# A change to a kernel

A Trainium2 kernel in raw Bass. Each change is traced through the code before it is run; then its result is given, and at the end why.

## The inputs

From the reference program:

~~~python
D_MODEL = 1024
BATCH = 1
SEQ = 256
DEPTH = 2
D_MIX = D_MODEL
HEAD_DIM = 64
M_WIDTH = D_MIX // 2
M_HEAD_DIM = 128
M_HEADS = M_WIDTH // M_HEAD_DIM
M_CHUNK = 64
CONV_W = 4
B_WIDTH = D_MIX // 4
B_HEADS = B_WIDTH // HEAD_DIM
MOBA_BLOCK = 256
MOBA_TOPK = 3
N_WIDTH = D_MIX // 4
N_HEADS = N_WIDTH // HEAD_DIM
CMP_LEN = 32
CMP_STRIDE = 16
CMP_HIDDEN = 128
SEL_BLOCK = 64
SEL_TOPK = 16
WINDOW = 512
Q_BLOCK = 64
D_FF = 4 * D_MODEL
ROPE_THETA = 500000.0
ROT_DIM = HEAD_DIM // 4
NORM_EPS = 1e-6
NEG = -1e30
BIG = 1e9
SPLITS = ((M_WIDTH,) * 4 + (M_HEADS, M_HEADS)
          + (B_WIDTH,) * 3
          + (N_WIDTH,) + (HEAD_DIM,) * 6
          + (3 * N_HEADS,))
D_IN = sum(SPLITS)
SPLIT_POINTS = tuple(int(v) for v in np.cumsum(SPLITS)[:-1])
CHUNK = 64
Q_BLOCK_2 = 128
N_HEADS_DIFF = 4
DIFF_V_DIM = 2 * HEAD_DIM
N_HEADS_SB = 8
N_HEADS_FOX = 8
W_DIFF = N_HEADS_DIFF * DIFF_V_DIM
W_SB = N_HEADS_SB * HEAD_DIM
W_FOX = N_HEADS_FOX * HEAD_DIM
def setup_inputs(seed=0):
    out = dict(first_inputs(seed))
    for name, value in second_inputs(seed + 1).items():
        if name != "x":
            out[name + "_2"] = value
    return out
def setup_inputs(seed=0):
    import zlib
    import numpy as np
    out = dict(_drawn_inputs(seed))
    spreads = {}
    factors = {'m_norm': 4.388,
     'moba_qk_norm': 8.0,
     'nsa_q_norm': 8.0,
     'nsa_k_norm': 8.0,
     'cmp_pe': 8.0,
     'diff_subln_2': 7.181,
     'pre_norm_2': 2.988,
     'post_norm_2': 4.612}
    for name, (base, spread) in spreads.items():
        noise = np.random.default_rng([zlib.crc32(name.encode()), seed]).standard_normal(out[name].shape)
        drawn = base * np.exp(spread * noise) if base else spread * noise
        out[name] = __import__('jax').numpy.asarray(drawn.astype(out[name].dtype))
    for name, factor in factors.items():
        out[name] = (out[name] * factor).astype(out[name].dtype)
    return out
~~~

## The kernel

This version passes the check below. Parts that the changes do not touch are left out, as marked.

~~~python
from contextlib import ExitStack
import numpy as np
import concourse.bass as bass
from concourse import mybir
F32 = mybir.dt.float32
F32R = mybir.dt.float32r
BF16 = mybir.dt.bfloat16
ALU = mybir.AluOpType
ACT = mybir.ActivationFunctionType
AX = mybir.AxisListType
LOG_EXP = "natural_log_exp_and_others"
P = 128
T = 256
NT = T // P
D = 1024
KD = D // P
L = 2
# ... lines 18 to 23 left out
NC_CMP = 15
COLS1 = 3476
REST0 = 2048
RESTW = COLS1 - REST0
# ... lines 28 to 39 stand in the diff
PROJ1 = [4, 5, 6, 0, 1, 2, 3]
PROJ2 = list(range(12))
DVE_TURNED = 9
FEATURE1 = (0, 1)
FEATURE2 = (4, 5, 8, 9)
LAM_INIT = [0.8 - 0.6 * float(np.exp(-0.3 * l)) for l in range(L)]
C_ID, C_FREE, C_CAUSAL, C_CHUNK, C_STRICT, C_LE, C_RTRI, C_ONES, C_NONES = (128 * n for n in range(9))
# ... lines 47 to 51 left out
C_END = C_SUM4 + 16
# ... lines 53 to 76 left out
def hybrid_blocks(nc, x, w_in, b_if, conv_qk, m_norm, moba_qk_norm, nsa_q_norm, nsa_k_norm, cmp_pe,
                  cmp_w1, cmp_w2, w_out, norm_mix, norm_ffn, w_ff1, w_ff2, w_in_2, forget_bias_2,
                  diff_lambda_2, diff_subln_2, w_out_2, pre_norm_2, post_norm_2, consts, selector, out):
    bank_of, nth, at_unit, uses = {}, {}, {}, [0] * 8
    units, unit_no = [], {}
    counts = {"unit": 0}
    timeline = [[[] for _ in range(L)] for _ in range(2)]
    steps = None
    R_ROWS = [2 * l for l in range(L)] + [4 + l for l in range(L)]
    def use(key, bank):
        bank_of[key], nth[key] = bank, uses[bank]
        uses[bank] += 1
        at_unit[key] = len(units)
    def done(key):
        at_unit[key] = len(units)
    def unit(key, src, split=True, closes=None, lo_on="vector", place=True):
        if closes is None:
            counts["unit"] += 1
        unit_no[key] = len(units)
        units.append(dict(key=key, src=src, split=split, closes=closes, n_done=counts["unit"], lo_on=lo_on))
        if place:
            steps.append(key)
    def step(*key):
        steps.append(key)
# ... lines 101 to 103 left out
    def order_in_norm(n, i, u):
        return 2 * i + u if n == 5 else 2 * u + i
    def proj_unit(b, l, w, j, bp, q, cols, lo_on, place=True):
        n = min(512, cols - 512 * j)
        src = w[256 * q:256 * q + 256, 512 * j:512 * j + n].rearrange("(k p) c -> p k c", p=P)
# ... lines 109 to 115 left out
    def out_unit(name, w, f, first, last, place=True):
# ... lines 117 to 120 left out
    def tail(name, w, fs, n, order):
        first = len(units)
# ... lines 123 to 150 left out
    def stick_steps(l, h, stage):
# ... lines 152 to 156 left out
        elif stage == "V":
            if h % 4 == 0:
                use(("stick", l, "O", h // 4), 7)
            if h % 4 == 3:
                done(("stick", l, "O", h // 4))
        step("stick", l, stage, h)
    def single(bank, *key):
        use(key, bank)
        step(*key)
# ... lines 166 to 173 stand in the diff
        start = [13, 14, 15, 16] + list(range(18, 26))
        CONV_AT = {17: (0,), 18: (1,), 19: (2,), 20: (3, 4), 21: (5,), 22: (6,), 23: (7,)}
        def heads1(p):
            for stage, lag in (("V", 4), ("T", 2), ("E", 1), ("S", 0)):
                for h in range(12):
                    if stage == "V" and h > 8:
                        lag = 3
                    first = start[h - h % 2] if stage in ("E", "S") else start[h]
                    if first + lag == p:
                        head_steps(("att1", l), h, stage, 4)
# ... lines 184 to 187 left out
        for bp, j in enumerate(PROJ1):
            for q in range(4):
# ... lines 190 to 237 left out
                if p == 16:
                    single(2, "hidden", l)
                if p == 17:
                    single(3, "turn", l, 2)
                    single(2, "turn", l, 3)
                if p == 18:
                    single(2, "cmp_kv", l)
                    single(3, "turn", l, 5)
# ... lines 246 to 261 stand in the diff
                if p == 27:
                    m_scores(0, 2)
                    m_scores(1, 3)
                    m_scores(2, 4)
                    m_scores(3, 5)
                for c in CONV_AT.get(p, ()):
                    step("conv", l, c)
# ... lines 269 to 287 stand in the diff
                single(5, "mix_turn", 0, l, 1)
                if l == 0:
                    step("ff_params")
        tail(("out", 0, l), w_out[l], (1, 2, 3), 2 * l + 1, (0, 2, 1, 3))
        def ff1(t):
            for i in range(2):
                use(("ff1", l, t, i), 4 + 2 * (t % 2) + i)
# ... lines 295 to 304 left out
        def ff2(t):
# ... lines 306 to 313 left out
    for l in range(L):
        steps = timeline[1][l]
        if l > 0:
            norm_turn(5, 0, 0)
            norm_turn(5, 0, 1)
            first = len(units)
# ... lines 320 to 383 left out
    with ExitStack() as ctx:
        def sb(name, shape, dt=F32):
            return ctx.enter_context(nc.sbuf_tensor(name, shape, dt))
        def sem(name):
            return ctx.enter_context(nc.semaphore(name))
        bank = [ctx.enter_context(nc.psum_tensor(f"bank{b}", [P, 512], F32)) for b in range(8)]
        bank_filled = [sem(f"bank_filled{b}") for b in range(8)]
        bank_freed = [sem(f"bank_freed{b}") for b in range(8)]
# ... lines 392 to 394 left out
        h_hi = sb("h_hi", [P, KD, T], F32R)
        h_lo = sb("h_lo", [P, KD, T], F32R)
        const = sb("const", [P, C_END])
        sel = sb("sel", [STACK, 8 * P], F32R)
        masks = sb("masks", [P, 2 * P], BF16)
        x_sb = sb("x_sb", [P, NT, D])
# ... lines 401 to 406 stand in the diff
        vecs_at = nc.sbuf_base - 4 * 2 * 3072
        vec = vecs[:, 0:3072].rearrange("p (i s d) -> p i s d", i=NT, d=HD)
        vecT = vecs[:, 3072:6144].rearrange("p (s t) -> p s t", t=T)
# ... lines 410 to 412 left out
        bif = sb("bif", [P, L, 8])
        g_vec = sb("g_vec", [P, L, 6, HD])
# ... lines 415 to 433 left out
        o_tmp = sb("o_tmp", [P, 512])
        flag = sb("flag", [P, 2])
        sq_out = sb("sq_out", [P, P])
        r_row = sb("r_row", [P, T])
        at = [0]
# ... lines 439 to 490 left out
        y_diff = xn[:, :, 0:512].rearrange("p i (h d) -> p i h d", d=P)
        y_tmp = xn[:, :, 512:1024].rearrange("p i (h d) -> p i h d", d=P)
        mixT_hi = [exact("mixT_hi0", vecs_at, 3072, 4, T), exact("mixT_hi1", arena_at, 6144, 4, T), h_hi]
        mixT_lo = [exact("mixT_lo0", vecs_at, 4096, 4, T), exact("mixT_lo1", arena_at, 7168, 4, T), h_lo]
# ... lines 495 to 503 stand in the diff
        raw_arrived = [sem(f"raw_arrived{s}") for s in range(SLOTS)]
        unit_done = sem("unit_done")
        hi_ready = sem("hi_ready")
        lo_ready = {"vector": sem("lo_ready_vector"), "pool": sem("lo_ready_pool")}
        x_loaded = [sem(f"x_loaded{q}") for q in range(4)]
        prm_rows_loaded, post_loaded = sem("prm_rows_loaded"), sem("post_loaded")
        const_loaded, ident_loaded, gain_loaded = sem("const_loaded"), sem("ident_loaded"), sem("gain_loaded")
# ... lines 511 to 523 stand in the diff
        logf_ready, a_ready, m_ready = sem("logf_ready"), sem("a_ready"), sem("m_ready")
        conv_done, conv_silu = sem("conv_done"), sem("conv_silu")
        intra_exp, intra_masked = sem("intra_exp"), sem("intra_masked")
        stabilizer, hid_exp = sem("stabilizer"), sem("hid_exp")
        kc_ms, kc_rstd, kc_ready = sem("kc_ms"), sem("kc_rstd"), sem("kc_ready")
        cmp_shifted, cmp_exp, cmp_ready = sem("cmp_shifted"), sem("cmp_exp"), sem("cmp_ready")
        nsa_exp, o_gained = sem("nsa_exp"), sem("o_gained")
        exp_ready = sem("exp_ready")
        h_ms_ready, m_ms_ready, m_rstd_ready = sem("h_ms_ready"), sem("m_ms_ready"), sem("m_rstd_ready")
        diff_weights, diff_mixed = sem("diff_weights"), sem("diff_mixed")
        nsa_mixed, mlstm_mixed, fox_mixed = sem("nsa_mixed"), sem("mlstm_mixed"), sem("fox_mixed")
        u_hi_ready, u_ready = sem("u_hi_ready"), sem("u_ready")
        sel_ready = sem("sel_ready")
        lam_dots, lam_exp = sem("lam_dots"), sem("lam_exp")
        stick_log = sem("stick_log")
        y_sumsq, y_ms, y_rstd = sem("y_sumsq"), sem("y_ms"), sem("y_rstd")
        def filled(eng, key):
# ... lines 541 to 546 stand in the diff
                eng.wait_ge(unit_done, u["n_done"])
            else:
                filled(eng, u["closes"])
        def slot(store, u):
            n, k, c = unit_no[u["key"]], u["src"].shape[1], u["src"].shape[2]
# ... lines 552 to 573 left out
        def _(sp):
            def wide(a):
                return a.partition_broadcast(P)
            def load_parameters(n):
                if n == 3:
                    sp.dma_start(bif[:, :, :], wide(b_if)).then_inc(bif_loaded, 16)
                    sp.dma_start(const[:, C_ID + P:C_END], consts[:, C_ID + P:C_END]).then_inc(const_loaded, 16)
                elif n == 4:
                    sp.dma_start(prm_rows[0:64, 0:P], conv_qk.rearrange("l w (k p) -> (l w k) p", p=P)).then_inc(prm_rows_loaded, 16)
                    sp.dma_start(prm_rows[0:64, P:2 * P], cmp_pe.rearrange("l v (a b) d -> (l v a) (b d)", b=2))\
                        .then_inc(prm_rows_loaded, 16)
                elif n == 5:
                    sp.dma_start(mix[0:STACK, :, D:D + 512], selector.rearrange("h (i c) -> h i c", i=NT)).then_inc(selector_loaded, 16)
                    sp.dma_start(g_vec[:, :, 0:2, :], wide(moba_qk_norm)).then_inc(g_loaded, 16)
                elif n == 6:
                    sp.dma_start(g_vec[:, :, 2, :], wide(nsa_q_norm)).then_inc(g_loaded, 16)
                    sp.dma_start(g_vec[:, :, 3:6, :], wide(nsa_k_norm)).then_inc(g_loaded, 16)
                elif n == 10:
                    sp.dma_start(w2c[:, :, :, :], cmp_w2.rearrange("l v e d -> e l v d")).then_inc(w2c_loaded, 16)
                elif n == 12:
                    sp.dma_start(m_gain[:, :, :], wide(m_norm)).then_inc(m_gain_loaded, 16)
                elif n in (14, 15):
# ... lines 596 to 598 left out
                    sp.dma_start(f_bias[:, l:l + 1], forget_bias_2[l].unsqueeze(1)).then_inc(second_loaded, 16)
                elif n == 17:
                    sp.dma_start(lam_v[:, :, :, :], wide(diff_lambda_2)).then_inc(second_loaded, 16)
                elif n == 18:
                    sp.dma_start(sub_gain[:, :, :], wide(diff_subln_2)).then_inc(second_loaded, 16)
            def load_x(q):
                c = slice(q * 256, q * 256 + 256)
# ... lines 606 to 615 stand in the diff
                        w1 = cmp_w1[l, k // 2].rearrange("(h b a p) e -> h p b a e", p=P, a=4, b=2)[k % 2]
                        for b in range(2):
                            sp.dma_start(cmp_homes[k][:, b, :].rearrange("p (a e) -> p a e", e=P), w1[:, b]).then_inc(cmp_loaded[k], 16)
            load_x(0)
            for n, u in enumerate(units):
                if n >= SLOTS:
                    old = units[n - SLOTS]
                    if old["split"]:
                        sp.wait_ge(lo_ready[old["lo_on"]], old["n_lo"])
                    else:
                        released(sp, n - SLOTS)
                sp.dma_start(slot(raw, u), u["src"]).then_inc(raw_arrived[n % SLOTS], 16)
                if n < 3:
                    load_x(n + 1)
# ... lines 630 to 636 stand in the diff
        def _(pe):
            def open_bank(key):
                if nth[key]:
                    pe.wait_ge(bank_freed[bank_of[key]], nth[key])
                return bank[bank_of[key]]
            def close(mm, key):
                mm.then_inc(bank_filled[bank_of[key]], 1)
# ... lines 644 to 657 left out
            def features_there(n):
                def there(i, k):
                    if n == 0:
                        drained(pe, ("norm", 0, k // 2 % 2, k // 4))
# ... lines 662 to 673 stand in the diff
                    mm = exact_product(ps[:, 0:n], (h_hi[:, k, t], h_lo[:, k, t]), (hi[:, kk, :], lo[:, kk, :]),
                                       k == 0, k == KD - 1)
                return mm
            def token_unit(key, uses_of, q, there):
                for i in range(NT):
                    mm = token_products(key, uses_of, q, there, i)
# ... lines 680 to 698 left out
            def out_unit_products(key, name, hi_f, lo_f, first, last=False, accs=range(4)):
                hi, lo = weights(key)
                for a in accs:
                    i, half = divmod(a, 2)
# ... lines 703 to 715 left out
            def turn(key, src, chunks):
                ps = open_bank(key)
                for n, (k, i) in enumerate(chunks):
                    mm = pe.transpose(ps[:, n * P:(n + 1) * P], src[:, i, k * P:(k + 1) * P], ident)
                close(mm, key)
            def even_odd_tokens(l, key):
                for i in range(NT):
                    drained(pe, ("proj", 0, l, 6, i))
# ... lines 724 to 737 left out
            def head_inputs(kind, l, stage, h):
# ... lines 739 to 749 left out
                for key in inputs.get((kind, stage, h), []):
                    drained(pe, key)
                if (kind, stage, h) == ("fox", "S", 0):
                    pe.wait_ge(a_ready, l + 1)
            def score_pair(kind, l, h):
# ... lines 755 to 758 left out
                for lo, i in blocks:
                    cols = (i + 1) * P
# ... lines 761 to 765 left out
                if last == "bias":
                    for lo, i in blocks:
                        cols = (i + 1) * P
# ... lines 769 to 788 left out
            def head_stage(kind, l, stage, h):
# ... lines 790 to 806 left out
                else:
                    g, r = divmod(h, GROUPS[kind])
                    last = kind == "diff" or r == GROUPS[kind] - 1
                    drained(pe, (*name, "T", h))
# ... lines 811 to 815 left out
                    if last:
                        close(mm, (*name, "O", g))
            def turn_normed(s):
# ... lines 819 to 842 stand in the diff
            def factor_row(s):
                pe.wait_ge(diag_ready, R_ROWS.index(s[1]) + 1)
                ps = open_bank(s)
                for i in range(NT):
                    mm = pe.matmul(ps[:, i * P:(i + 1) * P], const[:, C_ONES:C_ONES + P], r_diag[:, i, :], start=True, stop=True)
# ... lines 848 to 867 stand in the diff
                    elif kind == "proj":
                        _, b, _, j, q = s
                        both = [("proj", b, l, j, i) for i in range(2)]
                        there = features_there(n0) if j == PROJ1[0] else None
                        if l == 0 and there and q < 3:
                            first_unit(s, both, q, there)
# ... lines 874 to 884 left out
                    elif kind == "gate_row":
                        drained(pe, ("gate_sum", l))
# ... lines 887 to 912 left out
                    elif kind == "cmp":
                        v = s[2]
                        if v == 0:
                            ps = open_bank(("hidden_parts", l))
                            drained(pe, ("turn", l, 4))
# ... lines 918 to 925 left out
                    elif kind == "hidden":
                        ps = open_bank(s)
                        drained(pe, ("hidden_parts", l))
# ... lines 929 to 932 left out
                    elif kind == "cmp_kv":
                        ps = open_bank(s)
                        pe.wait_ge(w2c_loaded, 16)
                        drained(pe, ("hidden", l))
# ... lines 937 to 945 left out
                    elif kind == "cmp_s":
                        if s[2]:
                            continue
                        drained(pe, ("turn", l, 5))
                        drained(pe, ("cmp_kT", l))
# ... lines 951 to 966 left out
                    elif kind == "cmp_o":
                        drained(pe, ("cmp_pT", l))
# ... lines 969 to 1015 left out
                    elif kind == "ff1":
                        _, _, t, q = s
                        there = features_there(n0 + 1) if t == 0 else None
# ... lines 1019 to 1025 left out
            for l in range(L):
                for s in timeline[1][l]:
# ... lines 1028 to 1032 left out
                    elif kind == "proj":
                        _, b, _, j, q = s
                        both = [("proj", b, l, j, i) for i in range(2)]
                        there = features_there(4 + l) if j == PROJ2[0] else None
                        (feature_unit if j in FEATURE2 else token_unit)(s, both, q, there)
                    elif kind == "proj_tile":
                        i, uses_of = s[3], [("proj", 1, l, 0, c) for c in range(2)]
# ... lines 1040 to 1049 left out
                    elif kind == "turn2":
                        pe.wait_ge(vec_ready, 2 * L + l + 1)
# ... lines 1052 to 1066 left out
                    elif kind == "stick" and s[2] == "V":
# ... lines 1068 to 1070 left out
                        drained(pe, ("stick", l, "R", h))
# ... lines 1072 to 1079 left out
                    elif kind == "mix_turn":
# ... lines 1081 to 1083 left out
                        else:
                            if g == 1:
                                drained(pe, ("stick", l, "O", 1))
# ... lines 1087 to 1089 left out
                    elif kind == "out":
                        f = s[4]
                        if f % 4 == 0:
                            for i in range(NT):
                                drained(pe, ("mix_turn", 1, l, f // 4, i))
# ... lines 1095 to 1100 left out
        def _(act):
            step = [0]
            n_split = [0]
            def link(ins):
                step[0] += 1
                ins.then_inc(scalar_step, 1)
                act.wait_ge(scalar_step, step[0])
            def free(ins, key):
                ins.then_inc(bank_freed[bank_of[key]], 1)
                drained(act, key)
            def split_to(n):
                while n_split[0] <= min(n, len(units) - 1):
                    m = n_split[0]
                    n_split[0] += 1
                    u = units[m]
                    if not u["split"]:
                        continue
                    act.wait_ge(raw_arrived[m % SLOTS], 16 * (m // SLOTS + 1))
                    if m >= SLOTS:
                        released(act, m - SLOTS)
                    act.activation(slot(w_hi, u), slot(raw, u), ACT.Copy).then_inc(hi_ready, 1)
            def src(key):
                split_to(at_unit[key] + AHEAD - 1)
                filled(act, key)
                return bank[bank_of[key]]
# ... lines 1126 to 1148 stand in the diff
                if stage == "E":
                    split_to(at_unit[(*name, "S", h)] + AHEAD - 1)
                    n = nth_head(kind, l, h)
                    drained(act, (*name, "S", h))
                    g, r = divmod(h, GROUPS[kind])
                    slot_p, nb = probs[:, h % 3, :], row_nb[:, n % 4, :]
                    link(act.activation(slot_p[:, 0:P], slot_p[:, 0:P], ACT.Exp, scale=-1.0,
                                        bias=nb[:, 0:1], accum_out=row_sum[:, g % 2, r, 0:1]))
                    act.activation(slot_p[:, P:3 * P], slot_p[:, P:3 * P], ACT.Exp, scale=-1.0,
                                   bias=nb[:, 1:2], accum_out=row_sum[:, g % 2, r, 1:2]).then_inc(exp_ready, 1)
# ... lines 1159 to 1170 stand in the diff
                    kind = s[0]
                    if s in unit_no:
# ... lines 1173 to 1179 stand in the diff
                    elif kind == "r_row":
                        free(act.activation(r_row[:, :], src(s)[:, 0:T], ACT.Copy), s)
                    elif kind == "params":
                        act.wait_ge(selector_loaded, 16)
                        act.activation(sel[:, :].rearrange("h (i c) -> h i c", i=NT), mix[0:STACK, :, D:D + 512], ACT.Copy).then_inc(sel_ready, 1)
                        free(act.activation(prm[:, :], src(s)[:, 0:128], ACT.Copy), s)
                    elif kind == "evac":
                        j = s[3]
                        if j == PROJ1[0]:
                            act.wait_ge(rstd_ready, 4 * l + NT)
# ... lines 1190 to 1196 left out
                        for i in range(NT):
# ... lines 1198 to 1202 left out
                            if j == 2:
                                free(act.activation(v_aug[:, i, :, 0:P], ps[:, :].rearrange("p (h d) -> p h d", d=P), ACT.Copy,
                                                    scale=r), key)
# ... lines 1206 to 1209 left out
                        if j == 6:
                            act.activation(n_gate, rest[:, :, 1416:1428], ACT.Exp, scale=-1.0).then_inc(nsa_exp, 1)
# ... lines 1212 to 1215 left out
                    elif kind in ("vec_a", "vec_b"):
# ... lines 1217 to 1220 left out
                        elif s[2] == 1:
                            act.wait_ge(vec_ms, 2 * l + (1 if kind == "vec_a" else 2))
                            link(act.activation(v_r[:, :, v0:v1], v_ms[:, :, v0:v1], ACT.Ln))
                            act.activation(v_r[:, :, v0:v1], v_r[:, :, v0:v1], ACT.Exp, scale=-0.5).then_inc(vec_rstd, 1)
# ... lines 1225 to 1227 left out
                    elif kind == "m_rows":
                        ps = src(s)
                        drained(act, ("gate_sum", l))
# ... lines 1231 to 1244 left out
                    elif kind == "m_exp":
                        if s[2] == 0:
                            drained(act, ("m_col", l))
                            act.activation(e_m[:, :, 0:4], m_tok[:, :, 0:4], ACT.Exp).then_inc(stabilizer, 1)
                        u = s[2]
                        act.activation(intra[:, 2 * u:2 * u + 2, :], intra[:, 2 * u:2 * u + 2, :], ACT.Exp,
# ... lines 1251 to 1257 stand in the diff
                                       ACT.Exp, scale=-1.0).then_inc(hid_exp, 1)
                    elif kind == "cmp_kT":
                        free(act.activation(kcT[:, :], src(s)[:, 0:NC_CMP], ACT.Copy), s)
                    elif kind == "cmp_exp":
                        act.wait_ge(cmp_shifted, l + 1)
                        act.activation(p_cmp[:, :, :, 0:NC_CMP], p_cmp[:, :, :, 0:NC_CMP], ACT.Exp, scale=SCALE).then_inc(cmp_exp, 1)
# ... lines 1264 to 1291 left out
            for l in range(L):
                for s in timeline[1][l]:
# ... lines 1294 to 1304 left out
                    elif kind == "forget_log":
                        act.wait_ge(gate_abs, L + l + 1)
# ... lines 1307 to 1310 left out
                    elif kind == "evac":
                        j = s[3]
                        if j == 0:
                            act.wait_ge(rstd_ready, NT * (4 + l) + NT)
                        for i in range(NT):
# ... lines 1316 to 1320 left out
                            if j < 2:
                                free(act.activation(vec[:, i, 8 * j:8 * j + 8, :].rearrange("p s d -> p (s d)"), ps[:, :], ACT.Copy,
                                                    scale=r), key)
# ... lines 1324 to 1329 left out
                    elif kind == "turn2":
                        u = s[2]
                        free(act.activation(vecT[:, 2 * u:2 * u + 2, :], src(s)[:, :].rearrange("p (c t) -> p c t", c=2), ACT.Copy), s)
                        if u == 3:
                            act.dma_start(post_gain, post_norm_2[l].partition_broadcast(P)).then_inc(post_loaded, 16)
# ... lines 1335 to 1353 left out
        def _(pool):
            step = [0]
            n_split = [0]
            def link(ins):
                step[0] += 1
                ins.then_inc(pool_step, 1)
                pool.wait_ge(pool_step, step[0])
            def split_to(n):
                while n_split[0] <= min(n, len(units) - 1):
                    m = n_split[0]
                    n_split[0] += 1
                    u = units[m]
                    if u["split"] and u["lo_on"] == "pool":
                        pool.wait_ge(hi_ready, u["n_hi"])
                        pool.tensor_tensor(slot(w_lo, u), slot(raw, u), slot(w_hi, u).bitcast(F32), ALU.subtract)\
                            .then_inc(lo_ready["pool"], 1)
            def row_rstd(n):
                for i in range(NT):
                    pool.wait_ge(sumsq_ready, NT * n + i + 1)
                    r = rstd[:, n, i:i + 1]
                    link(pool.tensor_scalar(ms[:, n, i:i + 1], ss[:, n, i:i + 1], 1.0 / D, EPS, ALU.mult, ALU.add))
                    ins = pool.tensor_tensor(r, ms[:, n, i:i + 1], half_neg[:, 0:1], ALU.pow)
                    if n < 2 * L and n % 2:
                        link(ins)
# ... lines 1378 to 1384 stand in the diff
            pool.memset(vc_diag[:, :, :], 0.0).then_inc(pads_cleared, 1)
            pool.memset(blocks[:, 32 * NC_CMP:], 0.0).then_inc(pads_cleared, 1)
            pool.memset(p_cmp[:, :, :, :], 0.0).then_inc(pads_cleared, 1)
            for l in range(L):
                for s in timeline[0][l]:
                    kind = s[0]
                    if s in unit_no:
# ... lines 1392 to 1408 left out
                    elif kind == "evac" and s[3] == 3:
                        for i in range(NT):
                            drained(pool, ("proj", 0, l, 3, i))
# ... lines 1412 to 1420 left out
            for l in range(L):
                for s in timeline[1][l]:
# ... lines 1423 to 1429 left out
                    elif s == ("diff", l, "V", 6):
                        pool.wait_ge(h_ms_ready, l + 1)
                        for i in range(NT):
                            drained(pool, ("proj", 1, l, 3, i))
# ... lines 1434 to 1448 left out
        def _(dve):
            step = [0]
            n_split = [0]
            n_turned = [0]
            def link(ins):
                step[0] += 1
                ins.then_inc(vector_step, 1)
                dve.wait_ge(vector_step, step[0])
            def free(ins, key):
                ins.then_inc(bank_freed[bank_of[key]], 1)
                drained(dve, key)
            def split_to(n):
                while n_split[0] <= min(n, len(units) - 1):
                    m = n_split[0]
                    n_split[0] += 1
                    u = units[m]
                    if u["split"] and u["lo_on"] == "vector":
                        dve.wait_ge(hi_ready, u["n_hi"])
                        dve.tensor_tensor(slot(w_lo, u), slot(raw, u), slot(w_hi, u).bitcast(F32), ALU.subtract)\
                            .then_inc(lo_ready["vector"], 1)
            def src(key):
                split_to(at_unit[key] + AHEAD - 1)
                filled(dve, key)
                return bank[bank_of[key]]
            def tt(out, a, b, op):
                link(dve.tensor_tensor(out, a, b, op))
            def signal(sem_):
                dve.tensor_copy(flag[:, 0:1], flag[:, 1:2]).then_inc(sem_, 1)
            def turned(key, hi, lo):
                ps = src(key)
# ... lines 1479 to 1508 stand in the diff
                ps = src(key)
                xs = x_sb[:, i, half * 512:(half + 1) * 512]
                if name[0] == "out":
                    free(dve.tensor_tensor(xs, xs, ps[:, :], ALU.add), key)
# ... lines 1513 to 1521 stand in the diff
                    ins = dve.tensor_scalar(r_diag[:, i, :], ident, rstd[:, n, i:i + 1], None, ALU.mult)
                    if i == 0:
                        link(ins)
                    else:
                        ins.then_inc(diag_ready, 1)
            def rope(s0, s1):
# ... lines 1528 to 1538 left out
                dve.tensor_tensor(b, t[2], t[3], ALU.add).then_inc(vec_ready, 1)
# ... lines 1540 to 1549 left out
            for l in range(L):
# ... lines 1551 to 1555 left out
                def mean_squares(v0, v1, idx):
                    dve.wait_ge(squared, idx)
                    link(dve.tensor_reduce(v_ss[:, :, v0:v1], squares[:, :, v0:v1, :], AX.X, ALU.add))
                    dve.tensor_scalar(v_ms[:, :, v0:v1], v_ss[:, :, v0:v1], 1.0 / HD, EPS, ALU.mult, ALU.add).then_inc(vec_ms, 1)
# ... lines 1560 to 1566 left out
                def epilogue1(g):
# ... lines 1568 to 1581 left out
                    dve.tensor_tensor(dst, dst, t, ALU.add).then_inc(nsa_mixed, 1)
                for s in timeline[0][l]:
# ... lines 1584 to 1604 left out
                    elif kind == "gate_log":
                        for i in range(NT):
                            drained(dve, ("proj", 0, l, 4, i))
# ... lines 1608 to 1615 left out
                        dve.tensor_tensor(lf, lf, e, ALU.subtract).then_inc(logf_ready, 1)
# ... lines 1617 to 1684 left out
                    elif kind == "conv":
# ... lines 1686 to 1688 left out
                        acc = m_qk[:, c, :]
# ... lines 1690 to 1798 left out
            for l in range(L):
                def combine_diff(g):
                    first, second = probs[:, (2 * g) % 3, :], probs[:, (2 * g + 1) % 3, :]
# ... lines 1802 to 1818 left out
                def gated(name, p, g, weights):
# ... lines 1820 to 1823 left out
                    if g == 0:
                        for i in range(NT):
                            drained(dve, ("proj", 1, l, 4 * p + 3, i))
# ... lines 1827 to 1836 left out
                for s in timeline[1][l]:
# ... lines 1838 to 1846 left out
                    elif kind == "evac" and s[3] in FEATURE2:
                        if s[3] == 4:
                            drained(dve, ("r_row", 4 + l))
# ... lines 1850 to 1855 left out
                    elif kind == "forget_f":
                        drained(dve, ("r_row", 4 + l))
                        free(dve.tensor_tensor(rows[0:8, 2, :], src(s)[0:8, 0:T], r_row[0:8, :], ALU.mult), s)
                        link(dve.tensor_scalar(rows[0:8, 2, :], rows[0:8, 2, :], f_bias[:, l:l + 1], None, ALU.add))
                    elif kind == "forget_log":
                        f, e = rows[0:8, 2, :], rows[0:8, 1, :]
                        dve.scalar_tensor_tensor(e, f, -1.0, f, ALU.mult, ALU.min).then_inc(gate_abs, 1)
                        dve.wait_ge(gate_log, L + l + 1)
# ... lines 1864 to 1878 left out
                        dve.tensor_reduce(lam[:, 0:2], prod, AX.X, ALU.add).then_inc(lam_dots, 1)
# ... lines 1880 to 1882 left out
                    elif kind == "rope2":
                        for j in (0, 1):
                            for i in range(NT):
                                drained(dve, ("proj", 1, l, j, i))
# ... lines 1887 to 1908 left out
                    elif kind == "post_norm":
# ... lines 1910 to 1912 left out
                        dve.tensor_scalar(y_mean[:, i:i + 1], y_sum[:, i:i + 1], 1.0 / D, EPS, ALU.mult, ALU.add).then_inc(y_ms, 1)
# ... lines 1914 to 1916 left out
                        for half in range(2):
                            key = ("out", 1, m, "acc", 2 * i + half)
                            c = slice(half * 512, (half + 1) * 512)
# ... lines 1920 to 1930 stand in the diff
def kernel(**inputs):
    import concourse.bacc as bacc
    from concourse.bass_utils import run_bass_kernel_spmd
# ... lines 1934 to 1944 left out
~~~

## The check

Each version is built for the chip and then run in the instruction-level simulator with its race detector on. The run must end, and the outputs must be finite and agree with the reference within bounds. A version can fail by a data race, a semaphore race, a deadlock, NaN or inf, wrong values, a read of memory that it has not written, or a refusal by the build. The simulator fills memory that was never written with NaN and refuses most reads of bytes that still belong to an earlier tile.

## Change 1, to the kernel above

~~~diff
--- before.py
+++ after.py
@@ -28,12 +28,11 @@
 NVEC = 22
 KMIX2 = 12
 SLOTS = 4
-WARM = 18
-GAIN_WARM, STAY_WARM = 6, 14
+WARM, STAY_WARM = 30, 24
 LOWEST = -3.0e38
 STACK = 104
 SECOND_LOADS = 6
-CMP_FIRST = 5
+CMP_AT = [8, 10, 12, 14]
 UNIT = 1024
 AHEAD = 3
 ARENA = 10240
@@ -166,8 +165,8 @@
     for l in range(L):
         steps = timeline[0][l]
         if l == 0:
-            for half in range(2):
-                use(("first_gain", half), 2 + half)
+            single(3, "gain_turn")
+            at_unit[steps[-1]] = -AHEAD
             for q in range(4):
                 norm_turn(0, q % 2, q // 2)
                 at_unit[steps[-1]] = q + 1 - AHEAD if q else -AHEAD
@@ -246,16 +245,16 @@
                 if p == 20:
                     single(1, "cmp_kT", l)
                 if p == 21:
-                    single(0, "mix_turn", 0, l, 2)
-                if p == 22:
                     single(0, "cmp_s", l, 0)
                     single(1, "cmp_s", l, 1)
+                if p == 22:
                     step("cmp_shift", l)
                 if p == 23:
                     step("cmp_exp", l)
                 if p == 24:
                     step("cmp_norm", l)
                 if p == 25:
+                    single(2, "mix_turn", 0, l, 2)
                     single(3, "cmp_pT", l)
                 if p == 26:
                     single(3, "cmp_o", l)
@@ -269,19 +268,20 @@
                 if p == 25:
                     step("conv_silu", l)
         for p, f in enumerate((4, 5, 6, 7, 0), 28):
+            heads1(p)
             out_unit(("out", 0, l), w_out[l], f, f == 4, False)
-            heads1(p)
             if p == 28:
+                single(7, "mix_turn", 0, l, 3)
                 m_values(0, 6)
                 m_values(1, 4)
+                step("mlstm_end", l, 0, 0)
                 m_values(2, 5)
+                at_unit["mlstm", l, "O", 2] += 1
             if p == 29:
-                step("mlstm_end", l, 0, 0)
-                single(7, "mix_turn", 0, l, 3)
                 m_values(3, 6)
                 step("mlstm_end", l, 0, 1)
+                step("mlstm_end", l, 1, 0)
             if p == 30:
-                step("mlstm_end", l, 1, 0)
                 step("mlstm_end", l, 1, 1)
                 single(4, "mix_turn", 0, l, 0)
             if p == 31:
@@ -401,6 +401,7 @@
         xn = sb("xn", [P, NT, D])
         mix = sb("mix", [P, NT, KMIX2 * P])
         gain = sb("gain", [P, D])
+        gain_cols = sb("gain_cols", [P, 3 * L * KD])
         arena = sb("arena", [P, ARENA])
         arena_at = nc.sbuf_base - 4 * ARENA
         vecs = sb("vecs", [P, 2 * 3072])
@@ -495,9 +496,12 @@
         softp = vecs[:, 3072 + 2048:3072 + 2048 + 768].rearrange("p (b t) -> p b t", b=2)
         post_gain = vecs[:, 1536:1536 + D]
         prm_rows = o_tmp[:, 0:2 * P]
-        gain_row, ones_row = mix[0:1, 1, 0:D], r_row[0:1, 0:P]
+        gain_rows = o_tmp[0:3 * L * KD, 2 * P:3 * P]
         ident = const[:, C_ID:C_ID + P]
         ident_b, strict_b = (masks[:, n * P:(n + 1) * P] for n in range(2))
+        def gain_col(n, k):
+            first = KD * (n // 2 + L * (n % 2) if n < 2 * L else n)
+            return gain_cols[:, first + k:first + k + 1]
         def conv_col(l, tap, c):
             n = (l * 4 + tap) * 8 + c
             return prm[:, n:n + 1]
@@ -511,13 +515,12 @@
         bif_loaded, g_loaded, w2c_loaded, m_gain_loaded = sem("bif_loaded"), sem("g_loaded"), sem("w2c_loaded"), sem("m_gain_loaded")
         selector_loaded, second_loaded, warm_set = sem("selector_loaded"), sem("second_loaded"), sem("warm_set")
         rows_cleared, pads_cleared = sem("rows_cleared"), sem("pads_cleared")
-        gain_row_loaded, ones_set = sem("gain_row_loaded"), sem("ones_set")
         diag_ready = sem("diag_ready")
         cmp_loaded = [sem(f"cmp_loaded{n}") for n in range(4)]
         half_neg_set = sem("half_neg_set")
         out_stored = sem("out_stored")
         vector_step, scalar_step, pool_step = sem("vector_step"), sem("scalar_step"), sem("pool_step")
-        x_tile_ready, sumsq_ready, rstd_ready, xn_ready = sem("x_tile_ready"), sem("sumsq_ready"), sem("rstd_ready"), sem("xn_ready")
+        x_half_ready, sumsq_ready, rstd_ready = sem("x_half_ready"), sem("sumsq_ready"), sem("rstd_ready")
         turned_hi = sem("turned_hi")
         gate_abs, gate_log = sem("gate_abs"), sem("gate_log")
         squared, vec_ms, vec_rstd, vec_ready = sem("squared"), sem("vec_ms"), sem("vec_rstd"), sem("vec_ready")
@@ -541,6 +544,16 @@
             eng.wait_ge(bank_filled[bank_of[key]], nth[key] + 1)
         def drained(eng, key):
             eng.wait_ge(bank_freed[bank_of[key]], nth[key] + 1)
+        def x_half_written(eng, n, i, half):
+            if n == 2 * L + 1:
+                eng.wait_ge(x_half_ready, 2 * i + half + 1)
+            else:
+                drained(eng, ("out", 0, n // 2, "acc", 2 * i + half) if n % 2 else ("ff2", n // 2 - 1, "acc", 2 * i + half))
+        def normed_parts(n, i, u):
+            if n == 0:
+                q = 2 * u + i
+                return [(2 * q + c, slice(0, T), slice(c * T, c * T + T)) for c in range(2)]
+            return [(4 * u + c, slice(i * P, i * P + P), slice(c * P, c * P + P)) for c in range(4)]
         def released(eng, n):
             u = units[n]
             if u["closes"] is None:
@@ -606,10 +619,10 @@
                 sp.dma_start(x_sb[:, :, c], x.rearrange("b (i p) d -> p (b i) d", p=P)[:, :, c]).then_inc(x_loaded[q], 16)
             def load_cmp_weights(n):
                 for l in range(L):
-                    at = n - unit_no["proj", 0, l, PROJ1[0], 0] - CMP_FIRST
-                    if at in (0, 2, 4, 6):
-                        k = at // 2
-                        if k == 0:
+                    at = n - unit_no["proj", 0, l, PROJ1[0], 0]
+                    if at in CMP_AT:
+                        k = CMP_AT.index(at)
+                        if k == 0 and l:
                             filled(sp, ("norm", 2 * l, 1, 1))
                         elif k == 2 and l == 0:
                             sp.wait_ge(sel_ready, 1)
@@ -630,7 +643,7 @@
                 load_parameters(n)
                 load_cmp_weights(n)
             for i in range(NT):
-                sp.wait_ge(x_tile_ready, NT * (3 * L - 1) + i + 1)
+                sp.wait_ge(x_half_ready, 4 * (L - 1) + 2 * i + 2)
                 sp.dma_start(out[0, i * P:(i + 1) * P, :], x_sb[:, i, :]).then_inc(out_stored, 16)
             sp.wait_ge(out_stored, 16 * NT)
         @block.tensor
@@ -662,12 +675,14 @@
                     elif k % 4 == 0:
                         drained(pe, ("norm", n, i, k // 4))
                 return there
-            def token_products(key, uses_of, q, there, i):
+            def token_products(key, uses_of, q, there, i, turned_inside=None):
                 hi, lo = weights(key)
                 n = hi.shape[2]
                 ps = open_bank(uses_of[i]) if q == 0 else bank[bank_of[uses_of[i]]]
                 for kk in range(2):
                     k = 2 * q + kk
+                    if kk and turned_inside:
+                        turn_normed(turned_inside)
                     if there and kk == 0:
                         there(i, k)
                     t = slice(i * P, (i + 1) * P)
@@ -819,24 +834,16 @@
                 _, n, i, u = s
                 if n == 0:
                     q = 2 * u + i
-                    if i:
-                        drained(pe, ("first_gain", u))
-                    else:
-                        pe.wait_ge(xn_ready, u + 1)
-                    turn(s, xn, [(2 * q + c, i) for c in range(2) for i in range(NT)])
+                    pe.wait_ge(x_loaded[q], 16)
+                    turn(s, x_sb, [(2 * q + c, i) for c in range(2) for i in range(NT)])
                     return
-                pe.wait_ge(xn_ready, 4 * n - 2 + order_in_norm(n, i, u) + 1)
-                turn(s, xn, [(4 * u + c, i) for c in range(4)])
+                x_half_written(pe, n, i, u)
+                turn(s, x_sb, [(4 * u + c, i) for c in range(4)])
             def first_unit(s, uses_of, q, there):
                 for i in range(NT):
-                    mm = token_products(s, uses_of, q, there, i)
-                    if i == 0:
-                        turn_normed(("norm", 0, (q + 1) % 2, (q + 1) // 2))
+                    inside = ("norm", 0, (q + 1) % 2, (q + 1) // 2) if i == 0 else None
+                    mm = token_products(s, uses_of, q, there, i, inside)
                 finish_unit(mm, s)
-            def spread_gain(half):
-                ps = open_bank(("first_gain", half))
-                close(pe.matmul(ps[:, :], ones_row, gain_row[:, 512 * half:512 * half + 512], start=True, stop=True),
-                      ("first_gain", half))
             def keep_warm(count):
                 for n in range(count):
                     pe.matmul(bank[6][:, 0:2 * P], masks[:, 0:P], masks[:, :], start=True, stop=True)
@@ -848,20 +855,18 @@
                 close(mm, s)
             pe.wait_ge(warm_set, 1)
             keep_warm(WARM)
-            pe.wait_ge(ones_set, 1)
-            pe.wait_ge(gain_row_loaded, 16)
-            spread_gain(0)
-            keep_warm(GAIN_WARM)
             pe.wait_ge(ident_loaded, 16)
             for l in range(L):
                 n0 = 2 * l
                 for s in timeline[0][l]:
                     kind = s[0]
-                    if kind == "norm":
+                    if kind == "gain_turn":
+                        pe.wait_ge(gain_loaded, 16 * 3)
+                        close(pe.transpose(open_bank(s)[:, 0:3 * L * KD], gain_rows, const[0:3 * L * KD, C_ID:C_ID + 3 * L * KD]), s)
+                    elif kind == "norm":
                         if s[1] or s[2:] == (0, 0):
                             turn_normed(s)
                         if s == ("norm", 0, 0, 0):
-                            spread_gain(1)
                             keep_warm(STAY_WARM)
                     elif kind == "r_row":
                         factor_row(s)
@@ -1126,23 +1131,18 @@
             def turned(key, dst):
                 ps = src(key)
                 act.activation(dst, ps[:, :].rearrange("p (c t) -> p c t", c=dst.shape[1]), ACT.Copy).then_inc(turned_hi, 1)
-            def load_gain(n):
-                act.dma_start(gain[:, :], GAINS[n].partition_broadcast(P)).then_inc(gain_loaded, 16)
             def norm_step(n, i, u):
-                if n == 0:
-                    q = 2 * u + i
-                    turned(("norm", 0, i, u), h_hi[:, 2 * q:2 * q + 2, :])
-                    return
-                turned(("norm", n, i, u), h_hi[:, 4 * u:4 * u + 4, i * P:(i + 1) * P])
-                if i == NT - 1 and u == 1 and n + 1 < 3 * L and not (n < 2 * L and n % 2 == 0):
-                    load_gain(n + 1)
+                ps = src(("norm", n, i, u))
+                for k, tokens, cols in normed_parts(n, i, u):
+                    act.activation(h_hi[:, k, tokens], ps[:, cols], ACT.Copy, scale=gain_col(n, k)).then_inc(turned_hi, 1)
             def row_squares(n):
                 for i in range(NT):
                     if n == 0:
                         for q in range(4):
                             act.wait_ge(x_loaded[q], 16)
                     else:
-                        act.wait_ge(x_tile_ready, NT * (n - 1) + i + 1)
+                        for half in range(2):
+                            x_half_written(act, n, i, half)
                     act.activation(mix[:, i, 0:D], x_sb[:, i, :], ACT.Square, accum_out=ss[:, n, i:i + 1]).then_inc(sumsq_ready, 1)
             def softmax_stage(kind, l, stage, h):
                 name = (kind, l)
@@ -1159,12 +1159,9 @@
                 elif stage == "T" and (kind != "att1" or h < DVE_TURNED):
                     ps = src((*name, "T", h))
                     free(act.activation(probsT[:, h % 3, :], ps[:, 0:384], ACT.Copy), (*name, "T", h))
-            GAINS = []
-            for l in range(L):
-                GAINS += [norm_mix[l], norm_ffn[l]]
-            GAINS += [pre_norm_2[l] for l in range(L)]
-            act.dma_start(gain_row, GAINS[0].unsqueeze(0)).then_inc(gain_row_loaded, 16)
             act.dma_start(const[:, C_ID:C_ID + P], consts[:, C_ID:C_ID + P]).then_inc(ident_loaded, 16)
+            for n, w in enumerate((norm_mix, norm_ffn, pre_norm_2)):
+                act.dma_start(gain_rows[L * KD * n:L * KD * (n + 1), :], w.rearrange("l (k p) -> (l k) p", p=P)).then_inc(gain_loaded, 16)
             act.preload_act_table_set(LOG_EXP)
             for l in range(L):
                 for s in timeline[0][l]:
@@ -1173,7 +1170,9 @@
                         split_to(unit_no[s] + AHEAD)
                     elif kind == "proj_tile":
                         split_to(unit_no["proj", 1, l, 0, 2] + s[3])
-                    if kind == "norm":
+                    if kind == "gain_turn":
+                        free(act.activation(gain_cols[:, :], src(s)[:, 0:3 * L * KD], ACT.Copy), s)
+                    elif kind == "norm":
                         norm_step(*s[1:])
                     elif kind == "stats":
                         row_squares(s[1])
@@ -1251,7 +1250,6 @@
                                        scale=-1.0).then_inc(intra_exp, 1)
                     elif kind == "hidden_parts":
                         free(act.activation(hid_parts[:, :, :], src(s)[:, 0:T].rearrange("p (v e) -> p v e", v=2), ACT.Copy), s)
-                        load_gain(2 * l + 1)
                     elif kind == "hidden":
                         ps = src(s)
                         act.activation(hid[:, 0, :, 0:NC_CMP], ps[:, 0:32].rearrange("p (v c) -> p v c", c=16)[:, :, 0:NC_CMP],
@@ -1378,7 +1376,6 @@
                         ins = pool.tensor_tensor(r, r, r, ALU.mult)
                     ins.then_inc(rstd_ready, 1)
             pool.memset(masks[:, :], 1.0).then_inc(warm_set, 1)
-            pool.memset(ones_row, 1.0).then_inc(ones_set, 1)
             pool.memset(half_neg, -0.5).then_inc(half_neg_set, 1)
             pool.wait_ge(half_neg_set, 1)
             pool.memset(row_stack[:, :].bitcast(F32), 0.0).then_inc(rows_cleared, 1)
@@ -1479,30 +1476,17 @@
                 n_turned[0] += 1
                 dve.wait_ge(turned_hi, n_turned[0])
                 free(dve.tensor_tensor(lo, ps[:, :].rearrange("p (c t) -> p c t", c=lo.shape[1]), hi.bitcast(F32), ALU.subtract), key)
-            def first_gained(q):
-                c, half = slice(q * 256, q * 256 + 256), q // 2
-                filled(dve, ("first_gain", half))
-                dve.wait_ge(x_loaded[q], 16)
-                g = bank[bank_of["first_gain", half]][:, q % 2 * 256:q % 2 * 256 + 256]
-                ins = dve.tensor_tensor(xn[:, :, c], x_sb[:, :, c], g.unsqueeze(1).broadcast_to([P, NT, 256]), ALU.mult)
-                if q % 2:
-                    free(ins, ("first_gain", half))
-                else:
-                    ins.then_inc(xn_ready, 1)
             def norm_step(n, i, u):
+                key = ("norm", n, i, u)
+                ps = src(key)
                 if n == 0:
-                    q = 2 * u + i
-                    split_to(q - 1)
-                    first_gained(q)
-                    turned(("norm", 0, i, u), h_hi[:, 2 * q:2 * q + 2, :], h_lo[:, 2 * q:2 * q + 2, :])
-                    return
-                c, t = slice(4 * u, 4 * u + 4), slice(i * P, (i + 1) * P)
-                turned(("norm", n, i, u), h_hi[:, c, t], h_lo[:, c, t])
-            def gained(n, i, half):
-                c = slice(half * 512, half * 512 + 512)
-                if i == 0 and half == 0:
-                    dve.wait_ge(gain_loaded, 16 * n)
-                dve.tensor_tensor(xn[:, i, c], x_sb[:, i, c], gain[:, c], ALU.mult).then_inc(xn_ready, 1)
+                    drained(dve, ("gain_turn",))
+                for k, tokens, cols in normed_parts(n, i, u):
+                    n_turned[0] += 1
+                    dve.wait_ge(turned_hi, n_turned[0])
+                    ins = dve.scalar_tensor_tensor(h_lo[:, k, tokens], ps[:, cols], gain_col(n, k), h_hi[:, k, tokens].bitcast(F32),
+                                                   ALU.mult, ALU.subtract)
+                free(ins, key)
             def residual(name, a, n):
                 i, half = divmod(a, 2)
                 key = (*name, "acc", a)
@@ -1513,9 +1497,6 @@
                 else:
                     dve.wait_ge(rstd_ready, NT * n)
                     free(dve.scalar_tensor_tensor(xs, ps[:, :], rstd[:, n - 1, i:i + 1], xs, ALU.mult, ALU.add), key)
-                gained(n, i, half)
-                if half:
-                    signal(x_tile_ready)
             def factor_diag(n):
                 dve.wait_ge(rstd_ready, NT * n + NT)
                 for i in range(NT):
@@ -1920,11 +1901,7 @@
                             ps = src(key)
                             free(dve.scalar_tensor_tensor(o_tmp[:, :], ps[:, :], y_rs[:, i:i + 1], post_gain[:, c],
                                                           ALU.mult, ALU.mult), key)
-                            ins = dve.tensor_tensor(x_sb[:, i, c], x_sb[:, i, c], o_tmp[:, :], ALU.add)
-                            link(ins)
-                            if m + 1 < L:
-                                gained(5, i, half)
-                        signal(x_tile_ready)
+                            dve.tensor_tensor(x_sb[:, i, c], x_sb[:, i, c], o_tmp[:, :], ALU.add).then_inc(x_half_ready, 1)
 _INS = ['x', 'w_in', 'b_if', 'conv_qk', 'm_norm', 'moba_qk_norm', 'nsa_q_norm', 'nsa_k_norm', 'cmp_pe', 'cmp_w1',
         'cmp_w2', 'w_out', 'norm_mix', 'norm_ffn', 'w_ff1', 'w_ff2', 'w_in_2', 'forget_bias_2', 'diff_lambda_2',
         'diff_subln_2', 'w_out_2', 'pre_norm_2', 'post_norm_2']
~~~

### Trace

1. Hunks in order.
   - Constants: `WARM, STAY_WARM = 30, 24`, `CMP_AT = [8, 10, 12, 14]`.
   - Schedule: `first_gain` (banks 2, 3) becomes `gain_turn` (bank 3). `mix_turn 2` moves from p 21, bank 0 to p 25, bank 2. `cmp_s` moves to p 21. `mix_turn 3`, `heads1` and the `mlstm_end` steps move within p 28 to 30.
   - Buffers: `gain_cols` [128, 48] is added, and `gain_rows` takes the place of `gain_row` and `ones_row`.
   - Semaphores: `x_tile_ready` and `xn_ready` become `x_half_ready` or bank counts. `gain_row_loaded` and `ones_set` go.
   - SP: the weight prefetch and final store waits change.
   - PE: it transposes `x_sb` instead of `xn`, and one transpose moves inside a product.
   - ACT and DVE: the gain is applied while the transpose bank is evacuated. The `gained` and `load_gain` calls go.

2. Gain rows. `gain_rows = o_tmp[0:48, 256:384]`, while `prm_rows` is `o_tmp[:, 0:256]`, so the columns are disjoint. Three DMAs of 16 partitions each add 16, and PE waits `gain_loaded, 16 * 3`. Only the full sum 48 satisfies that wait, so no partial completion can pass it. The operand [48,128] against a 48×48 identity corner gives [128,48]. `ident_loaded` is awaited just before the loop.

3. Index check. For n = 0, 1, 2, 3, `KD * (n // 2 + L * (n % 2))` gives 0, 16, 8, 24. For n = 4, 5, `KD * n` gives 32, 40. The rows hold norm_mix 0..15, norm_ffn 16..31 and pre_norm 32..47, so every column matches its gain.

4. Is `gain_cols` written before it is read? ACT's `free(act.activation(gain_cols...), s)` waits for its own bank count. DVE runs `drained(dve, ("gain_turn",))` for n = 0, and later norms follow that in order. `single` stores the key as the tuple `("gain_turn",)`, the same name. Its `at_unit` of -3 makes `split_to(-1)`, which does nothing. Both readers are covered.

5. Layout. At n = 0 and q = 1, PE writes (2,0),(2,1),(3,0),(3,1) into four 128-column pieces. `normed_parts` reads chunk 2 from 0:256 and chunk 3 from 256:512. At n = 5, i = 1, u = 1, it reads chunks 4..7 with tokens 128:256 from four 128-column pieces. Both agree with `turn`. `turned_hi` now counts two increments per n = 0 norm and four per later norm. ACT and DVE both iterate `normed_parts`, and `turned` still pairs one with one, so the counts stay aligned.

6. Operands. ACT Copy with a [128,1] scale already appears as `scale=r`. The DVE `scalar_tensor_tensor` has one PSUM tensor, one SBUF tensor and a [128,1] scalar, within the Trainium skill's "PSUM — Partial Sum Buffer" limit of one PSUM tensor input. Its result is x·gain minus the rounded high part, which is the correct low part.

7. Do ACT and DVE meet in one bank? ACT increments `turned_hi` after part 0 and goes straight to part 1. DVE then reads part 0 of that bank while ACT reads part 1. The old `turned` read the whole bank before signalling, so this overlap is new. The same Trainium skill page says that two engines on one bank and quadrant collide on the chip, reads against reads included. No byte is written by either side in PSUM, and the parts are disjoint columns, so no value depends on the order. Whether the check's detector counts a pair of reads is not shown by any printed line. This stays open as the main risk.

8. New PE reads of `x_sb`. For n = 0, `pe.wait_ge(x_loaded[q], 16)` covers the DMA. For n = 1 and n = 3, the wait is on the `out` accumulator's bank, freed by the very instruction that writes `xs`. For n = 2 and n = 4 it is `ff2` of layer 0 and 1. For n = 5 it is `x_half_ready` at 2i+half+1, and DVE increments in that order. The next writes to those bytes follow products made from the transposes, so a write cannot overtake the PE read.

9. ACT squares wait for both halves by the same function, which replaces the old tile signal. The final store waits 4·1+2·0+2 = 6, then 8. The second `post_norm` layer makes increments 5..8, so tile 0 is complete at 6 and tile 1 at 8.

10. The removed `link(ins)` in `post_norm`: could the second half's write to `o_tmp` overtake the add that reads it? Both are on DVE. The skill's VectorE page says that after an op the next does not start until the pipe empties. Its stale-data warning concerns read-after-write, whereas this is a write after a read. The first write still has `free`, which waits before the add reads.

11. Prefetch. `CMP_AT` gives positions 8, 10, 12, 14 and k = 0..3. The wait on norm (0,1,1) is dropped for layer 0 only. If home 0 is `xn`, nothing in the new layer-0 norm uses it. The home definitions are left out. For k = 2, `sel_ready` still guards. The `cmp` steps at p 13 and 14 that read these weights come after positions 8 and 10, and 12 and 14, and SP runs ahead of PE, so a wait cycle is not visible.

12. The inner transpose. With i = 0 and q = 0, PE does chunk 0, then turns norm q = 1, then chunk 1. The accumulation is in another key's bank, provided the norm banks differ, and `norm_turn` is left out. The new turn waits for loaded x and stands behind the product's own waits, which do not need this turn, so PE does not wait on itself.

13. Moved steps. `heads1` before `out_unit` changes unit positions. `at_unit["mlstm", l, "O", 2] += 1` needs that key from `m_values(2, 5)`, whose body is left out. `m_values(3, 6)` still follows `mlstm_end(0, 0)`, so bank 6 is reused in the old order. PE, ACT, Pool and DVE walk one step list and SP walks `units`, and nothing printed shows a backward wait.

14. Removed waits. `ones_row`, `gain_row` and the broadcast `gain` loads vanish along with their readers, so no wait for them is left stranded.

15. Weighing. Data ordering, indices and semaphore totals close on printed lines. The riskiest access is the split evacuation in step 7. Its data order is closed by `dve.wait_ge(turned_hi, n_turned[0])`, but the shared-bank reads are not separated, and a detector that counts them would report a bank conflict first. The unseen bank schedule is a smaller risk. The forecast is a narrow pass.

Verdict before the run: it passes the check (chance of passing: 58 in 100).

### Result

The version failed with a data race.

~~~text
PsumBankConflict: PSUM bank conflict (core 0): DVE READ(bank4) and the earlier Activation READ(bank4) both use PSUM bank 4, partitions 0-31, and nothing orders them: the earlier instruction is Activation instruction #7 and engine DVE is only synchronized with Activation instructions through #6.
Prior Instruction I-8325 : ACT Activation out=[dt.float32r@h_hi_set+256:[[2048, 128], [1, 256]]] in=[dt.float32@bank4_set+256:[[512, 128], [1, 256]], 0, dt.float32@gain_cols_set+1:[[48, 128], [1, 1]], 0] func=ActivationFunctionType.Copy  update:S[turned_hi]++1
Current Instruction I-10717 : DVE TensorScalarPtr wait:S[turned_hi]>=1 out=[dt.float32r@h_lo_set:[[2048, 128], [1, 256]]] in=[dt.float32@bank4_set:[[512, 128], [1, 256]], dt.float32@gain_cols_set:[[48, 128], [1, 1]], dt.float32@h_hi_set:[[2048, 128], [1, 256]]] op0=AluOpType.mult reverse0=False op1=AluOpType.subtract reverse1=False apply_transpose=False is_tensor_scalar_addr=False is_scalar_tensor_tensor=True is_tensor_tensor_scan=False negate_second_output=False 
~~~

## Trying a fix

Step 7 found this. On bank 4, DVE I-10717 waits only for `turned_hi` 1, counting Activation through #6, while Activation #7, I-8325, still reads columns 256 onward. DVE must count every part from `normed_parts` before its first read; this one wait serves all norms.

~~~diff
--- before.py
+++ after.py
@@ -1482,7 +1482,8 @@
                 if n == 0:
                     drained(dve, ("gain_turn",))
-                for k, tokens, cols in normed_parts(n, i, u):
-                    n_turned[0] += 1
-                    dve.wait_ge(turned_hi, n_turned[0])
+                parts = normed_parts(n, i, u)
+                n_turned[0] += len(parts)
+                dve.wait_ge(turned_hi, n_turned[0])
+                for k, tokens, cols in parts:
                     ins = dve.scalar_tensor_tensor(h_lo[:, k, tokens], ps[:, cols], gain_col(n, k), h_hi[:, k, tokens].bitcast(F32),
                                                    ALU.mult, ALU.subtract)
~~~

The wait becomes 2 for the first norm and rises by two or four per norm, the number of increments ACT makes, so every ACT read of the bank precedes every DVE read. ACT needs nothing from DVE between its parts, so no wait cycle appears, and the totals seen by `turned` are unchanged. The remaining risk is a fault hidden behind this one, in the moved bank schedule, the prefetch homes or the removed `link(ins)`. Chance of passing: 79 in 100.

The patched version failed with a data race.

~~~text
RaceCondition: Single-core race (core 0)
WRITE(o_tmp) without proper synchronization with prior op READ(o_tmp) which is DVE instruction #987, but this WRITE is only synchronized with DVE instructions through #986.
Prior Instruction I-12742 : DVE TensorTensor wait:S[bank_freed0]>=32 out=[dt.float32@x_sb_set:[[2048, 128], [1, 512]]] in=[dt.float32@x_sb_set:[[2048, 128], [1, 512]], dt.float32@o_tmp_set:[[512, 128], [1, 512]]] op=AluOpType.add  update:S[x_half_ready]++1
[cut]
~~~

### A second try, on top of the first

The first fault is gone, and one that it hid now shows; step 10 misjudged it. DVE #987, I-12742, is the `post_norm` add that reads `o_tmp` and increments `x_half_ready`. The message is cut before the writing instruction, likely the next half's `scalar_tensor_tensor` into `o_tmp`. That write is synchronized through #986 only: `free` waits for the product before the add, not for the add. On DVE, queue order does not satisfy the detector, even for a write after a read. The change set this off by removing `link(ins)`. The repair must make DVE wait for each add before the next write. Each layer makes four increments, in the order of `i` and `half`, so add m, i, half completes count `4 * m + 2 * i + half + 1`. Waiting on that existing semaphore needs no second increment.

~~~diff
--- before.py
+++ after.py
@@ -1904,4 +1904,5 @@
                                                           ALU.mult, ALU.mult), key)
                             dve.tensor_tensor(x_sb[:, i, c], x_sb[:, i, c], o_tmp[:, :], ALU.add).then_inc(x_half_ready, 1)
+                            dve.wait_ge(x_half_ready, 4 * m + 2 * i + half + 1)
 _INS = ['x', 'w_in', 'b_if', 'conv_qk', 'm_norm', 'moba_qk_norm', 'nsa_q_norm', 'nsa_k_norm', 'cmp_pe', 'cmp_w1',
         'cmp_w2', 'w_out', 'norm_mix', 'norm_ffn', 'w_ff1', 'w_ff2', 'w_in_2', 'forget_bias_2', 'diff_lambda_2',
~~~

The waits run 1 to 4 for layer 0 and 5 to 8 for layer 1, matching the final store's 6 and 8. Each is met by the add just issued, so DVE cannot block on another engine. That `m` is the layer rests on the removed `m + 1 < L`, since its assignment is left out. No count changes. A further hidden race, in the prefetch or the moved steps, is the main risk. Chance of passing: 82 in 100.

The patched version passed the check.

The passing run confirms that one wait per norm and one per `post_norm` half clear both reports; the patched version was not run on a chip. The first hunk gives up reading part 0 while ACT reads part 1, the overlap at fault. The second restores the order of the removed `link(ins)` and keeps the half-by-half signal. The second try guessed the writer, and took `m` from the removed `m + 1 < L`. The first hunk was run alone on the failing version and cleared the first report; the second was run only on top of it.

## Why change 1 failed

The rule that decides the first case comes from the message and from the PSUM page that step 7 cites: two engines may not be in one bank and quadrant at once, reads against reads and disjoint columns included. Before the change one ACT instruction read the whole bank, so DVE's single wait covered it.

A chip would be harmed if the reads overlapped in time, which the schedule allows: that page measures error 1004 and wrong data for colliding readers.

The second fault has its own rule. The detector asks for a completion wait or an explicit drain between a DVE instruction's read of a buffer and a later DVE instruction's write of it, even though one engine does both. `link(ins)` supplied that wait after each add. Whether a chip would let that write overtake the add's read was not tried.

The trace in hindsight. Step 7 found the exact pair and left it open as the main risk. Its false sentence is that "no value depends on the order" because nothing is written in PSUM and the parts are disjoint columns. The page it had just cited says the opposite: disjoint columns of one bank in one quadrant still collide, and colliding reads mostly return wrong data. Whether the detector counts two reads, which the step left open, is settled by the run: it does.

The overlap is allowed on every n = 0 bank and, with four parts, on later ones. Step 15 was right that the shared-bank reads are not separated, but it still forecast a pass. It was wrong that data ordering closes on printed lines: no completion wait stood between the add's read of `o_tmp` and the next write of it.

Step 10 asked the right question about `link(ins)` and closed it wrongly, as the second run showed. The page qualifies its sentence that the next op waits for the pipe: a next op that is not held starts earlier. The `free` that the step relied on comes before the add, so it cannot order the add's read before the next write.

To carry over. When one engine's whole-bank PSUM read is split into parts with a semaphore count per part, check that the second engine waits for the last part before touching that bank in a 32-partition quadrant that the parts use. Disjoint columns and read-only access do not make the overlap safe. When a wait is removed, check also which later write on the same engine it held back: this check does not accept queue order for a write after a read by two DVE instructions.
